# A change to a kernel

A Trainium2 kernel in raw Bass. Each change is traced through the code before it is run; then its result is given, and at the end why.

## The inputs

From the reference program:

~~~python
D_MODEL = 1024
BATCH = 1
SEQ = 512
DEPTH = 1
N_Q_HEADS = 8
N_KV_HEADS = 2
GROUP = N_Q_HEADS // N_KV_HEADS
HEAD_DIM = 64
ROT_DIM = HEAD_DIM // 4
ROPE_THETA = 500000.0
WINDOW = 128
ATTN_BLOCK = 128
ATTN_WIDTH = N_Q_HEADS * HEAD_DIM
KV_WIDTH = N_KV_HEADS * HEAD_DIM
HGRN_HEADS = 4
HGRN_KEY_DIM = 128
HGRN_VAL_DIM = 128
HGRN_KEY_WIDTH = HGRN_HEADS * HGRN_KEY_DIM
HGRN_WIDTH = HGRN_HEADS * HGRN_VAL_DIM
HGRN_CHUNK = 64
IN_SIZES = (ATTN_WIDTH, KV_WIDTH, KV_WIDTH,
            HGRN_KEY_WIDTH, HGRN_KEY_WIDTH, HGRN_WIDTH, HGRN_WIDTH,
            D_MODEL, D_MODEL)
IN_WIDTH = sum(IN_SIZES)
N_GROUPS = 4
EXPERTS_PER_GROUP = 8
N_EXPERTS = N_GROUPS * EXPERTS_PER_GROUP
TOP_K = 2
EXPERT_FF = 512
MOE_BLOCK = 128
NORM_EPS = 1e-6
CHUNK = 64
N_LEFT_CHUNKS = 8
BAND = (N_LEFT_CHUNKS + 1) * CHUNK
D_MIX = D_MODEL
D_ATTN = D_MIX // 2
N_HEADS = D_ATTN // HEAD_DIM
D_POOL = D_MIX - D_ATTN
POOL_WINDOWS = (2, 4, 8, 16)
N_POOL_GROUPS = len(POOL_WINDOWS)
def setup_inputs(seed=0):
    out = dict(first_inputs(seed))
    for name, value in second_inputs(seed + 1).items():
        if name != "x":
            out[name + "_2"] = value
    return out
def setup_inputs(seed=0):
    import zlib
    import numpy as np
    out = dict(_drawn_inputs(seed))
    spreads = {}
    factors = {'q_norm_w': 4.597,
     'k_norm_w': 7.335,
     'attn_sinks': 63.709,
     'hgrn_norm_w': 2.784,
     'b_router_group': 3.224,
     'q_norm_2': 7.971,
     'k_norm_2': 7.968}
    for name, (base, spread) in spreads.items():
        noise = np.random.default_rng([zlib.crc32(name.encode()), seed]).standard_normal(out[name].shape)
        drawn = base * np.exp(spread * noise) if base else spread * noise
        out[name] = __import__('jax').numpy.asarray(drawn.astype(out[name].dtype))
    for name, factor in factors.items():
        out[name] = (out[name] * factor).astype(out[name].dtype)
    return out
~~~

## The kernel

This version passes the check below. Parts that the changes do not touch are left out, as marked.

~~~python
from contextlib import ExitStack
import concourse.bass as bass
from concourse import mybir
ALU = mybir.AluOpType
ACT = mybir.ActivationFunctionType
AX = mybir.AxisListType
F32 = mybir.dt.float32
F32R = mybir.dt.float32r
I32 = mybir.dt.int32
U32 = mybir.dt.uint32
T, D, NB = 512, 1024, 4
EPS = 1e-6
WIN = 64
NE = 32
NP = NE // 2
GP = 2
# ... lines 17 to 31 left out
        self.sem, self.by, self.n, self.at, self.known = sem, by, 0, {}, False
# ... lines 33 to 35 left out
        assert self.known or key not in self.at, key
        self.at[key] = self.n
# ... lines 38 to 42 left out
        self.e, self.past = e, {}
    def wait_ge(self, sig, key):
        v = sig.value(key)
        if self.past.get(id(sig), 0) < v:
            self.past[id(sig)] = v
            self.e.wait_ge(sig.sem, v)
# ... lines 49 to 57 left out
        self.at = 0
        self.lo, self.hi = 0, 8
    def span(self, lo, hi):
        self.lo, self.hi, self.at = lo, hi, lo
# ... lines 62 to 69 left out
        self.at = b + n if b + n < self.hi else self.lo
# ... lines 71 to 79 left out
class Unit:
    def __init__(self, key, src, kc, n):
        self.key, self.src, self.kc, self.n = key, src, kc, n
        self.raw = self.hi = self.lo = self.slot = self.done = self.half = self.made = self.four = None
# ... lines 84 to 89 stand in the diff
        self.split = self.taken = 0
        self.spread, self.rounded = False, False
    def split_hi(self):
        self.steps.append(("hi", self.first + self.split))
        self.rounded = True
    def split_lo(self):
        self.steps.append(("lo", self.first + self.split))
        self.split += 1
        self.rounded = False
    def split_to(self, j):
        while self.split < min(j, len(self.units)):
            if self.units[self.split].four:
                u = self.first + self.split
# ... lines 103 to 106 left out
                self.split += 1
                self.rounded = False
                continue
            self.split_hi()
# ... lines 111 to 117 stand in the diff
        u = self.first + self.split
        if i == 0 and self.split < min(self.taken + 1, len(self.units)):
            self.steps.append(("hi", u, 0))
            self.rounded = True
        if i == 1 and self.rounded:
            self.steps.extend([("hi", u, 1), ("lo", u, 0)])
        if i == 2 and self.rounded:
            self.steps.append(("lo", u, 1))
            self.split += 1
            self.rounded = False
    def take(self, key):
        u = self.taken
        assert self.units[u].key == key, (self.units[u].key, key)
# ... lines 131 to 133 left out
def units(key, w, k0, k1, c0, c1):
# ... lines 135 to 139 left out
def make_plan_moe(I):
    plan = []
    for i in range(NP):
        for kind, name in (("g", "w_gate_experts"), ("u", "w_up_experts")):
            for h in range(2):
                for q in range(2):
                    w = I[name][0, 2 * i + q].rearrange("(p k) n -> p k n", k=8)
                    plan.append(Unit((kind, i, h), w[:, 4 * h:4 * h + 4, :], 4, FF))
        for h in range(2):
            for q in range(2):
                w = I["w_down_experts"][0, 2 * i + q].rearrange("(p k) n -> p k n", k=4)
                plan.append(Unit(("d", i, h), w[:, 2 * h:2 * h + 2, :], 2, D))
    return plan
FPARTS = [[(0, 512), (512, 1024)], [(1024, 1536), (1536, 2048)], [(2048, 2432), (2432, 2816)]]
NS = 2
class Four:
    def __init__(self, key, w11, w12, w21, w22, n):
# ... lines 157 to 172 stand in the diff
    wg, wu, wd = (I[f"{pre}_w_{n}_2"][0] for n in ("gate", "up", "down"))
    def rows(w, k, a, b):
        return w[k * 128:k * 128 + 512, a:b].rearrange("(k p) n -> p k n", p=128)
    def both(*a):
        q = units(*a)
        plan.extend(q)
        loads.extend(q)
    for w, m in (("g", wg), ("u", wu)):
        both((pre, w, 0, 0), m, 0, 8, *FPARTS[0][0])
    for what in SETS:
        key = (pre, *what)
        if what[0] == "gu":
# ... lines 185 to 231 left out
def dense_steps(S, feed, key, nu, nbk, order=None):
    for ui in range(nu):
# ... lines 234 to 245 left out
    for ui, i in order:
# ... lines 247 to 260 left out
def first_rows(S, feed):
    def split(u):
# ... lines 263 to 269 left out
    feed.split = 1
# ... lines 271 to 388 left out
        todo = [(h, lv) for h in range(4) for lv in range(8)]
# ... lines 390 to 439 left out
        at = S.index(("ev", ("wo", 0), i)) + 1
# ... lines 441 to 450 left out
        at = S.index(("ev", ("wo", 1), i)) + 1
        S[at:at] = follow[i]
def schedule_moe(S, loop):
# ... lines 454 to 484 left out
    for i in range(NP):
        g, more = i // GP, i // GP + 1 < NP // GP
# ... lines 487 to 503 left out
def schedule_opening(S, feed, tail):
    n = tail.index(next(q for q in tail if q[:3] == ("combine", NP - 1, 0)))
    at = tail.index(next(q for q in tail if q[:2] == ("down", NP - 1)))
    home = {(0, 0): 4, (0, 1): 5, (1, 0): 0, (1, 1): 1, (2, 0): 6, (2, 1): 7, (3, 0): 2, (3, 1): 3}
    u, key = feed.first, ("ffn1", "g", 0, 0)
# ... lines 509 to 512 left out
    own = len(S)
# ... lines 514 to 532 left out
    feed.split = 2
    done = tail[at:n] + [q for q in S[own:] if q[0] in ("down_part", "back", "added")]
# ... lines 535 to 537 left out
    key = (pre, "g", 0, 0)
# ... lines 539 to 541 left out
        for ui, i in [(1, b)] + rest:
# ... lines 543 to 545 left out
                S.extend([("ev", key, a), ("ev", key, b)] + turn_steps(pre, d, 4))
# ... lines 547 to 551 left out
        feed.taken = 2
    else:
        staged(S, feed, key, [(0, a), (0, b), (1, a), (1, b)] + rest,
               {(0, b): turn_steps(pre, c, 4), (1, a): turn_steps(pre, d, 6), (1, c): [("split", 3)]})
def schedule_ffn(S, feed, pre, order, name):
    first_gate_ffn(S, feed, pre, order)
    key = (pre, "u", 0, 0)
    for ui in range(2):
        u = feed.take(key)
        for j, i in enumerate(range(4) if ui else order):
            S.append(("mm", key, ui, i, u))
            if ui:
                S.append(("ev", key, i))
            elif j == 1:
                S.extend([("whole", pre, 0), ("whole", pre, 1)])
            elif j == 2:
# ... lines 568 to 607 stand in the diff
            S.extend(ahead if j == 0 else ())
            S.append(("seven", (pre, *what), j, u))
            feed.split_first()
            S.extend(behind[j])
    p = len(FPARTS) - 1
    key = (pre, "d", p, 0)
# ... lines 614 to 626 stand in the diff
    if name != "final":
        last[(0, 3)] = turn_steps(name, 0, 4)
        u = feed.first + feed.split
        last[(1, 2)] = [("turn_rows", name, 1, 6), ("hi", u, 0), ("hi", u, 1), ("lo", u, 0), ("lo", u, 1), ("turned", name, 1, 6)]
        del last[(1, 3)]
        feed.split += 2
    staged(S, feed, (pre, "d", p, 1), [(0, 0), (0, 1), (1, 0), (1, 1), (0, 2), (0, 3), (1, 2), (1, 3)], last)
    if name == "final":
        S.append(("normed", name, 3))
    else:
        S.extend([("hi", u + 1, 0), ("normed", name, 2), ("hi", u + 1, 1), ("normed", name, 3)])
def split_left(pre, p, w):
    return [("sum_hi", pre, p, w), ("sum_lo", pre, p, w)]
def schedule_mixer2(S, feed, p4, first4, next_feed):
# ... lines 641 to 665 left out
    def turned(n):
# ... lines 667 to 747 left out
        S.extend(norm_steps("ffn2", 3))
# ... lines 749 to 751 left out
        S.extend(norm_steps("ffn2", 2))
# ... lines 753 to 757 left out
    next_feed.split = 2
def program(nc, I, out):
# ... lines 760 to 765 left out
    def at(name, off, shape, dt=F32):
# ... lines 767 to 772 left out
    with ctx:
# ... lines 774 to 778 left out
        PS = ctx.enter_context(nc.psum_tensor("PS", [128, 8, 512], F32))
# ... lines 780 to 794 left out
        SM = at("SM", 19.25, [128, 184])
# ... lines 796 to 809 left out
        ws = SM[:, 140:148]
# ... lines 811 to 893 left out
        rows = {n: at(f"row_{n}", o, [128, D]) for n, o in (("n1", 88), ("ffn1", 92), ("n2", 104), ("ffn2", 108))}
# ... lines 895 to 899 left out
        XS3, XS2, XS4 = ([at(f"{n}{w}", o + 4 * i, [128, 4, 256], F32R)[:, :, :] for i, w in enumerate("hl")]
                         for n, o in (("XS3", 40), ("XS2", 32), ("XS4", 80)))
        X11, X12, X21, X22 = ([x[:, 4 * k:4 * k + 4, 256 * r:256 * r + 256] for x in (fxh, fxl)] for r, k in ((0, 0), (0, 1), (1, 0), (1, 1)))
        LB = [[at(f"LB{i}{w}", 108 + 8 * i + 4 * q, [128, 4, 256], F32R)[:, :, :] for q, w in enumerate("hl")] for i in range(3)]
        HF8 = at("HF8", 88, [128, 8, T])
# ... lines 905 to 911 stand in the diff
        RB = [at(f"RB{t}", (140, 20)[t], [128, 512]) for t in range(2)]
        xs2 = at("xs2", 32, [128, NB, D])
        xh2, xl2 = at("xh2", 48, [128, 8, T], F32R), at("xl2", 64, [128, 8, T], F32R)
        qn, kn, v2 = (at(n, 80 + 8 * i, [128, NB, 512]) for i, n in enumerate(("qn2", "kn2", "v2")))
# ... lines 916 to 923 left out
        S4 = at("S4", 21.75, [128, 32])
# ... lines 925 to 939 left out
        p_mm, a_ev, v_ev = sig("p_product"), sig("a_evicted"), sig("v_evicted")
# ... lines 941 to 943 left out
        a_sum, v_sum = sig("a_sum"), sig("v_sum")
# ... lines 945 to 968 left out
        def place_ffn(first, n, loads, at_raw, at_hl, at_fifth, own=()):
# ... lines 970 to 975 left out
            for j in range(n):
# ... lines 977 to 979 left out
                if j >= len(at_hl) and U[first + j - 2].half and u.n <= U[first + j - 2].n:
                    u.hl_first = [U[first + j - 2].half]
                if u.src is None:
                    u.raw = {"T2": u.four.t3, "T1": u.four.b11, "T4": u.four.b21}[u.made].raw
        def raw_ends(loads):
            return [raw_done([q for q in loads if q.raw is raw[r]][-1]) for r in range(4)]
        def place(first, n, raws, his, los, at_raw, at_hl):
            for j in range(n):
                u = U[first + j]
                r, h = j % len(raws), j % len(his)
                u.raw, u.hi, u.lo = raws[r], his[h], los[h]
                u.raw_free = at_raw[r] if j < len(raws) else split_events(first + j - len(raws))
# ... lines 992 to 998 stand in the diff
                ui = sum(1 for q in group[:j] if q.key == key)
                if group is not p2:
                    nbk = 4 if key[0][:3] != "ffn" or key[1] == "d" else 2
# ... lines 1002 to 1008 stand in the diff
        for j, u in enumerate(p4):
            u.done = (p_m2, ("wo2", 0, j // 2, j % 2))
        def ends(first, n, k, f):
# ... lines 1012 to 1017 left out
        moe_first = [hg_done + z_done, hg_done, hg_done + z_done + [(p_mm, (("ba", 1), 0, 3))], *r1, h1[0], h1[1], h1[0], h1[1],
# ... lines 1019 to 1036 left out
        before, experts, experts_again, after = [], [], [], []
# ... lines 1038 to 1045 left out
        n, done = schedule_opening(joint, feed3, experts_tail)
# ... lines 1047 to 1063 left out
        def x_ready(port, name, tb, c):
# ... lines 1065 to 1070 left out
            else:
                port.wait_ge(v_ev, (("ffn1" if name == "n2" else "ffn2", "d", 2, c), tb))
# ... lines 1073 to 1077 left out
        def operand(key):
            n = key[0]
            if n in ("ba", "bh"):
                xh, xl = (aTh, aTl) if n == "ba" else (hTh, hTl)
# ... lines 1082 to 1085 left out
            if n == "wo":
                def ready(port, k, i):
                    port.wait_ge(v_ev, ("mT", k))
# ... lines 1089 to 1091 left out
            if n in ("ffn1", "ffn2"):
                if key[1] == "d":
                    def ready(port, k, i):
                        port.wait_ge(v_ev, ("h", n, key[2], k // 3, i))
# ... lines 1096 to 1099 left out
        def left_ready(port, key, j):
            if key[1] == "s":
                port.wait_ge(v_sum, (SEVEN[j] + "l", key[0], key[2]))
            elif SEVEN[j][0] == "S":
                port.wait_ge(v_sum, (SEVEN[j] + "l", key[0], "x"))
        def at_set(key):
            return key[0], key[2], key[3]
# ... lines 1107 to 1116 left out
        def sp_program(sp):
# ... lines 1118 to 1141 left out
            for u in range(3, first3):
                for s, k in U[u].raw_free:
                    sp.wait_ge(s, k)
                load(u, d_w)
            yield None, {}
            for q in l3 + p4 + l5:
# ... lines 1148 to 1154 stand in the diff
                    sp.wait_ge(v_norm, ("final", "x", tb, c))
                    e.dma_start(out[0, tb * 128:tb * 128 + 128, c * 512:c * 512 + 512],
                                ot[:, tb, c * 512:c * 512 + 512]).then_inc(*d_out((tb, c)))
            sp.wait_ge(d_out, (NB - 1, 1))
            sp.wait_ge(d_z[0], 14)
            sp.wait_ge(d_z[1], 15)
        def sp_again(sp):
            e = sp.e
            for j, q in enumerate(p2):
                u = first_moe + j
                if j >= NU:
                    sp.wait_ge(again.p, p2[j - NU].key)
                dst = q.raw[:, 0:q.kc * q.n].rearrange("p (k n) -> p k n", k=q.kc)
                e.dma_start(dst, q.src).then_inc(*again.w[q.slot](u))
        def pool_program(pool):
            e = pool.e
            def z_load(c):
                pool.wait_ge(d_z[0], (10, 14)[c])
                pool.wait_ge(d_z[1], (11, 15)[c])
                if c == 0:
                    pool.wait_ge(p_mm, (("zb1",), 1, 3))
# ... lines 1176 to 1194 left out
            pool.wait_ge(p_mm, (("ffn1", "g", 0, 0), 1, 3))
# ... lines 1196 to 1199 left out
            def m2_bias():
# ... lines 1201 to 1205 left out
                pool.wait_ge(v_ev, (("ffn1", "d", 2, 1), 3))
# ... lines 1207 to 1210 left out
            def onto(t, src, key, f):
                dst = t.raw[:, 0:4 * t.n]
                e.dma_start(dst.rearrange("p (k n) -> p k n", k=4) if t is not f.b21 else dst, src, accum_op=ALU.add).then_inc(*d_T[key](f.key))
            def first_sum(f):
                pool.wait_ge(d_w[f.t3.slot], U.index(f.t3))
                onto(f.t3, f.b22.src, "T3", f)
            def seven(key, j, u):
                f = fours[key]
                nxt = SETS.index(key[1:]) + 1
                if j == 0:
                    if nxt == 1:
                        first_sum(f)
                    pool.wait_ge(v_lo, U.index(f.t3))
                    onto(f.t3, f.b11.src, "T2", f)
                elif j == 1:
                    pool.wait_ge(v_lo, U.index(f.b11))
                    onto(f.b11, f.t3.src, "T1", f)
                elif j == 2:
                    pool.wait_ge(v_lo, U.index(f.b21))
# ... lines 1230 to 1233 left out
                elif j == 6 and key == ("ffn1", "s", 1):
                    pool.wait_ge(v_sum, ("S3l", "ffn1", 1))
# ... lines 1236 to 1242 left out
        def pe_moe(pe, m, freed, todo):
            e = pe.e
            def taken(b):
                for s, k in freed.get(b, ()):
                    pe.wait_ge(s, k)
# ... lines 1248 to 1271 left out
            def gu(kind, i, h, b):
# ... lines 1273 to 1325 left out
        def pe_program(pe):
            e = pe.e
            freed = {}
            def taken(b):
                for s, k in freed.get(b, ()):
                    pe.wait_ge(s, k)
# ... lines 1332 to 1347 left out
            def turn_hidden(n, p, cut, tb, b):
                if (p, cut) == (0, 0):
                    src = sg4[tb]
                    pe.wait_ge(v_ev, ((n, "u", 0, 0), tb))
                else:
                    src = (SGT + RB)[tb]
                    pe.wait_ge(v_ev, (("ht", "hb")[tb // 2], n, p, cut, tb % 2))
# ... lines 1355 to 1358 left out
                freed[b] = [(v_ev, ("h", n, p, cut, tb))] if p == NS else [(a_ev, ("hT", n, p, cut, tb))]
            def seven(key, j, u):
                q = U[u]
                h, l = (x[:, 0:4 * q.n].rearrange("p (k n) -> p k n", k=4) for x in (q.hi, q.lo))
# ... lines 1363 to 1398 stand in the diff
                first = (u, 0) if u in halved else u
                pe.wait_ge(a_hi, first)
                pe.wait_ge(v_lo, first)
                b = q.kc if b is None else b
                if ui == 0 and a == 0:
# ... lines 1404 to 1406 left out
                k0 = 4 * ui
# ... lines 1408 to 1423 left out
                if b == q.kc:
                    x.then_inc(*p_mm((key, ui, i)))
            def ev(key, i):
# ... lines 1427 to 1477 left out
            def hg_products(h, lv, b):
                taken(b)
                if lv == 7:
                    pe.wait_ge(v_ev, (("qh",), h))
# ... lines 1482 to 1570 left out
            def m2_T(w, j, b):
# ... lines 1572 to 1644 left out
        def act_moe(act, m, todo):
# ... lines 1646 to 1657 left out
            def turn_h(i, b):
# ... lines 1659 to 1661 left out
                e.copy(HT[:, :, :].rearrange("p j f -> p (j f)"), PS[:, b, :]).then_inc(*m.a(("HT", i)))
            def down_part(i, b, h):
                if h == 0:
                    act.wait_ge(m.v, ("ws", i))
                    act.wait_ge(m.p, ("back", i - 1, 3, 1))
                act.wait_ge(m.p, ("d", i, h))
                e.activation(YH[:, h, :], PS[:, b + h, :], ACT.Copy, scale=ws[:, i % 8:i % 8 + 1]).then_inc(*m.a(("YH", i, h)))
            def down(i, b):
                if i == NP - 1 and not m.loop:
                    return
                act.wait_ge(m.v, ("ws", i))
                if i:
                    act.wait_ge(m.p, ("back", i - 1, 3, 1))
                for h in range(2):
                    act.wait_ge(m.p, ("d", i, h if i == NP - 1 else 1))
                    e.activation(YH[:, h, :], PS[:, b + h, :], ACT.Copy, scale=ws[:, i % 8:i % 8 + 1]).then_inc(*m.a(("YH", i, h)))
            todo.update({"cols": cols, "hidden": hidden, "turn_h": turn_h, "down": down, "down_part": down_part})
        def act_program(act):
            e = act.e
            def rounded(u, part=None):
# ... lines 1682 to 1684 left out
                if q.made:
                    act.wait_ge(d_T[q.made], q.four.key)
# ... lines 1687 to 1690 left out
                e.copy(q.hi[:, a:b], q.raw[:, a:b]).then_inc(*a_hi((u, 0) if part == 0 else u))
            def half(name, tb):
# ... lines 1693 to 1695 left out
            def normed(name, tb):
# ... lines 1697 to 1703 left out
            def turned(name, tb, b):
# ... lines 1705 to 1711 left out
            def turn_hidden(n, p, cut, tb, b):
# ... lines 1713 to 1716 left out
                if p == NS:
                    act.wait_ge(p_mm, ((n, "s", NS - 1), 6, 1))
                    e.copy(fth[:, 3 * cut:3 * cut + 3, t], v).then_inc(*a_ev(("hT", n, p, cut, tb)))
                    return
                old = p - 1 if p else "x"
                if cut and tb >= 2:
                    act.wait_ge(v_sum, ("A22l", n, old) if p else ("S1", n, old))
                else:
                    act.wait_ge(v_sum, ("S4l" if cut else ("S2l", "S1l")[tb // 2], n, old))
                    if not cut and not p:
                        act.wait_ge(v_sum, ("S2", n, old))
                e.copy(HF8[:, 4 * cut:4 * cut + 4, t], v).then_inc(*a_ev(("hT", n, p, cut, tb)))
            def sum_hi(n, p, w):
                if w[0] == "S":
                    act.wait_ge(v_sum, (w, n, p))
                else:
                    for tb in ((2, 3) if w == "A22" else (0, 1)):
                        act.wait_ge(a_ev, ("hT", n, p, 0 if w == "A11" else 1, tb))
                j = SEVEN.index(w)
                if p == "x":
                    h = LEFT_X[j][0]
                    if w == "S1":
                        act.wait_ge(p_mm, ((n, "u", 0, 0), 1, 3))
                    else:
                        act.wait_ge(p_mm, ((n, "g", 0, 0), 1, 3))
                else:
                    h = LEFT_H[j][0]
                    if j >= 3:
                        act.wait_ge(p_mm, ((n, "s", p), j - 3, 1))
                    elif p:
                        act.wait_ge(p_mm, ((n, "s", p - 1), (6, 4, 5)[j], 1))
                e.copy(h, FROM[w]).then_inc(*a_sum((w, n, p)))
            def R1(n, p, cut, t):
                old = set_before(n, p, cut)
                act.wait_ge(p_mm, ((n, "gu", p, cut), 1, t))
                if old:
                    act.wait_ge(v_ev, ("hb", n, *old, t))
                w = FPARTS[p][cut][1] - FPARTS[p][cut][0]
                e.copy(RA[t][:, 0:w], PS[:, t, 0:w]).then_inc(*a_ev(("R1", n, p, cut, t)))
            def R2(n, p, cut, t):
                old = set_before(n, p, cut)
                act.wait_ge(p_mm, ((n, "gu", p, cut), 3, t))
                if old:
# ... lines 1760 to 1770 stand in the diff
                if old:
                    act.wait_ge(p_norm, ("hT", n, *old, t))
                w = FPARTS[p][cut][1] - FPARTS[p][cut][0]
                e.activation(SGT[t][:, 0:w], RA[t][:, 0:w], ACT.Silu).then_inc(*a_ev(("sg", n, p, cut, t)))
            def gate_end(n, p, cut, t):
                act.wait_ge(v_ev, ("C21", n, p, cut, t))
                w = FPARTS[p][cut][1] - FPARTS[p][cut][0]
                e.activation(RB[t][:, 0:w], RB[t][:, 0:w], ACT.Silu).then_inc(*a_ev(("sgb", n, p, cut, t)))
            def table():
                e.activation(warm, ones[:, 0:1], ACT.Sqrt).then_inc(*a_norm("table"))
            def norm(name, tb):
                c = slice(tb, tb + 1)
# ... lines 1783 to 1800 left out
            def ev(key, i):
                n = key[0]
                if n in by_scalar or n in by_both or (n in ("ffn1", "ffn2") and key[1] == "g") or (n == "in2" and key[1] != 0):
                    act.wait_ge(p_mm, (key, 1, i))
                o = PS[:, i, :]
                done = (key, i)
                if n == "kv":
                    e.copy(qkn[:, i, 8:10, :].rearrange("p h d -> p (h d)"), PS[:, i, 0:128]).then_inc(*a_ev((key, i, "k")))
                    e.copy(vn[:, i, :], PS[:, i, 128:256]).then_inc(*a_ev(done))
# ... lines 1810 to 1813 left out
                elif n == "ih":
                    e.copy(vh[:, i, :], o).then_inc(*a_ev(done))
# ... lines 1816 to 1818 left out
                elif n in ZS:
# ... lines 1820 to 1823 left out
                    e.copy(stg[c % 2][:, :], o).then_inc(*a_ev(done))
                    act.wait_ge(a_ev, done)
                    e.dma_start(zsp[c, :, :], stg[c % 2][:, :]).then_inc(*d_z[c % 2](c))
                elif n == "bh":
                    c = key[1]
                    act.wait_ge(v_ev, ("m", c, i))
# ... lines 1830 to 1833 left out
                elif n == "in2" and key[1] == 1:
                    e.copy(kn[:, i, :], o).then_inc(*a_ev(done))
                elif n == "in2" and key[1] == 3:
                    e.copy(up[:, i, 16:16 + T], o).then_inc(*a_ev(done))
                elif n == "in2" and key[1] == 2:
                    e.copy(v2[:, i, :], o).then_inc(*a_ev(done))
            def at_square():
                act.wait_ge(v_ev, (("qa",), 3))
# ... lines 1842 to 1848 left out
            def at_qT(j, b):
                act.wait_ge(p_at, ("qT", j))
                e.copy(qT[:, j, :], PS[:, b, :]).then_inc(*a_at(("qT", j)))
            def at_kT(j, b):
                act.wait_ge(p_at, ("kT", j))
                e.copy(kT[:, j, :], PS[:, b, :]).then_inc(*a_at(("kT", j)))
# ... lines 1855 to 1902 left out
            def at_high():
                act.wait_ge(a_at, ("o", 7))
                act.wait_ge(p_at, ("val", 7))
                for c in range(4):
                    e.copy(aTh[:, c, :], attnT[:, c, :]).then_inc(*a_hg(("aT", c)))
            def hg_tail3(h, b):
# ... lines 1909 to 1911 left out
                e.copy(KN[:, :, :].rearrange("p c k -> p (c k)"), PS[:, b, 0:384]).then_inc(*a_hg(("KN", h)))
# ... lines 1913 to 1923 left out
            def hn_half(tb):
                act.wait_ge(v_ev, (("wo", 0), tb))
                e.activation(sqd[:, tb, :], x_sb[:, tb, 0:512], ACT.Square, accum_out=sh4[:, tb:tb + 1]).then_inc(*a_norm(("hn", "half", tb)))
            def norm_hn(tb):
                act.wait_ge(v_ev, (("wo", 1), tb))
# ... lines 1929 to 1931 left out
            def hn_turn(tb):
                act.wait_ge(p_rt, ("hnT", tb, 0))
                e.copy(hnT[:, 0:4, tb * 128:tb * 128 + 128], PS[:, 4 + 2 * (tb % 2), :].rearrange("p (c t) -> p c t", c=4)).then_inc(
# ... lines 1935 to 1957 left out
            def m2_norm(w):
                src, qs = (qn, kn)[w], QS2[:, 32 * w:32 * w + 32]
                for i in range(NB):
                    act.wait_ge(a_ev if w else v_ev, (("in2", w), i))
# ... lines 1962 to 1966 left out
            def m2_T(w, j, b):
# ... lines 1968 to 1970 left out
            def m2_exp(n):
# ... lines 1972 to 1978 left out
            def m2_turn(n, kb, b):
# ... lines 1980 to 1982 left out
                e.copy(P2[n % 2][kb][:, :, :].rearrange("p h q -> p (h q)"), PS[:, b, :]).then_inc(*a_m2(("P", n, kb)))
            def m2_values(n, b):
                qb, j = 3 - n // 2, n % 2
                q = slice(qb * 128, qb * 128 + 128)
                act.wait_ge(p_m2, ("val", n))
                act.wait_ge(p_mm, (("in2", 2), 1, 3))
                e.copy(a2h[:, 2 * j:2 * j + 2, q], PS[:, b, 0:256].rearrange("p (c q) -> p c q", c=2)).then_inc(*a_m2(("ah", n)))
            def m2_pooled(gi, b):
# ... lines 1991 to 1997 stand in the diff
                    todo[name](*a)
        def act_again(act):
            todo = {}
            act_moe(act, again, todo)
# ... lines 2002 to 2004 left out
        def dve_moe(dve, m, todo):
# ... lines 2006 to 2026 left out
            def slots_(i, b):
# ... lines 2028 to 2030 left out
                e.tensor_reduce(ws[:, i % 8:i % 8 + 1], PS[:, b, :], AX.X, ALU.add).then_inc(*m.v(("ws", i)))
# ... lines 2032 to 2040 left out
            def down_part(i, b, h):
                dve.wait_ge(m.v, ("ws", i))
# ... lines 2043 to 2045 left out
            def down(i, b):
                if i == NP - 1 and not m.loop:
                    return
                dve.wait_ge(m.v, ("ws", i))
# ... lines 2050 to 2062 left out
        def dve_program(dve):
# ... lines 2064 to 2073 left out
            def half(name, tb):
# ... lines 2075 to 2097 left out
            def normed(name, tb):
                rooted(name, tb)
                scaled(name, tb)
            def turned(name, tb, b):
# ... lines 2102 to 2107 left out
            def turn_hidden(n, p, cut, tb, b):
                if p == NS:
                    t = slice(tb * 128, tb * 128 + 128)
                    dve.wait_ge(a_ev, ("hT", n, p, cut, tb))
                    e.tensor_tensor(ftl[:, 3 * cut:3 * cut + 3, t], PS[:, b, 0:384].rearrange("p (k t) -> p k t", t=128),
                                    fth[:, 3 * cut:3 * cut + 3, t].bitcast(F32), ALU.subtract).then_inc(*v_ev(("h", n, p, cut, tb)))
            def whole(n, q):
# ... lines 2115 to 2117 left out
                e.tensor_tensor(HF8[:, k, :], fxh[:, k, :].bitcast(F32), fxl[:, k, :].bitcast(F32), ALU.add).then_inc(*v_sum(("whole", n, q)))
            def sum_(n, p, w):
                a11, a12, a21, a22 = (HF8[:, 4 * k:4 * k + 4, 256 * r:256 * r + 256] for r, k in ((0, 0), (0, 1), (1, 0), (1, 1)))
                done = v_sum((w, n, p))
                if p == "x":
                    dve.wait_ge(v_sum, ("whole", n, 1))
                else:
                    for tb in range(NB) if w == "S3" else (2, 3):
                        dve.wait_ge(a_ev, ("hT", n, p, 0 if w == "S3" else 1, tb))
                if w == "S3":
                    e.tensor_tensor(S3f[:, :, :], a11, a21, ALU.subtract).then_inc(*done)
                elif w == "S1":
                    e.tensor_tensor(a21, a22, a21, ALU.subtract).then_inc(*done)
                elif w == "S2":
                    dve.wait_ge(v_sum, ("S1", n, p))
                    e.scalar_tensor_tensor(out=a11, in0=a21, scalar=-1.0, in1=a11, op0=ALU.mult, op1=ALU.subtract).then_inc(*done)
                else:
                    dve.wait_ge(v_sum, ("S2", n, p))
                    e.scalar_tensor_tensor(out=a12, in0=a12, scalar=-1.0, in1=a11, op0=ALU.mult, op1=ALU.subtract).then_inc(*done)
            def sum_lo(n, p, w):
                h, l = (LEFT_X if p == "x" else LEFT_H)[SEVEN.index(w)]
                dve.wait_ge(a_sum, (w, n, p))
# ... lines 2140 to 2158 stand in the diff
            def hidden_end(n, p, cut, t):
                f = slice(0, FPARTS[p][cut][1] - FPARTS[p][cut][0])
                dve.wait_ge(a_ev, ("sgb", n, p, cut, t))
                dve.wait_ge(v_ev, ("C22", n, p, cut, t))
                e.scalar_tensor_tensor(out=RB[t][:, f], in0=RA[t][:, f], scalar=-1.0, in1=RB[t][:, f], op0=ALU.mult,
                                       op1=ALU.mult).then_inc(*v_ev(("hb", n, p, cut, t)))
            def seven_x(n, p, pr, t):
                r, c = QUARTER[pr]
                v = x_sb[:, 2 * r + t, c * 512:c * 512 + 512]
                dve.wait_ge(p_mm, ((n, "s", p), pr, t))
                if x_before(n, p, pr, t):
                    dve.wait_ge(v_sum, x_before(n, p, pr, t))
                e.scalar_tensor_tensor(out=v, in0=PS[:, BANK[pr] + t, :], scalar=-0.5 if c else 0.5, in1=v, op0=ALU.mult,
                                       op1=ALU.add).then_inc(*v_sum(("x", n, p, pr, t)))
# ... lines 2173 to 2184 left out
            def rope():
# ... lines 2186 to 2191 left out
                e.tensor_scalar(KF[:, :, :], ANG[:, :, :], 0.15915494309189535, None, ALU.mult).then_inc(*v_at("turns"))
                dve.wait_ge(v_at, "turns")
# ... lines 2194 to 2229 left out
            def ev(key, i):
# ... lines 2231 to 2233 left out
                if n in by_both:
                    v = (qh if n == "qh" else gs)[:, i, :]
                    dve.wait_ge(a_ev, done)
                    e.scalar_tensor_tensor(out=v, in0=v, scalar=1.0, in1=o, op0=ALU.add, op1=ALU.mult).then_inc(*v_ev(done))
                elif n == "qa":
                    dve.wait_ge(p_mm, (key, 1, i))
                    e.tensor_copy(qkn[:, i, 0:8, :].rearrange("p h d -> p (h d)"), o).then_inc(*v_ev(done))
                elif n == "ba":
                    c = key[1]
                    z = zr[c][2 * i]
                    dve.wait_ge(p_mm, (key, 0, i))
                    dve.wait_ge(a_ev, ("z", c, 2 * i))
                    e.scalar_tensor_tensor(out=z, in0=z, scalar=1.0, in1=o, op0=ALU.add, op1=ALU.mult).then_inc(*v_ev(done))
                elif n == "bh":
                    c = key[1]
                    z0, z1 = zr[c][2 * i], zr[c][2 * i + 1]
                    dve.wait_ge(p_mm, (key, 0, i))
                    dve.wait_ge(a_ev, ("z", c, 2 * i + 1))
                    e.scalar_tensor_tensor(out=z1, in0=z1, scalar=1.0, in1=o, op0=ALU.add, op1=ALU.mult).then_inc(*v_ev(done))
                    dve.wait_ge(v_ev, done)
                    dve.wait_ge(v_ev, (("ba", c), i))
                    e.tensor_tensor(z0, z0, z1, ALU.add).then_inc(*v_ev(("m", c, i)))
# ... lines 2256 to 2552 left out
            def m2_norm(w):
# ... lines 2554 to 2677 left out
        def run(e, name, whole, over):
            port = Port(e)
            for go_on, state in whole(port):
                port.wait_ge(v_rt, "P")
                r = e.value_load(PI[0:1, 0:1], min_val=0, max_val=T // WIN)
                counts, past, kept = [(s, s.n) for s in sigs], dict(port.past), dict(state)
# ... lines 2684 to 2789 left out
~~~

## The check

Each version is built for the chip and then run in the instruction-level simulator with its race detector on. The run must end, and the outputs must be finite and agree with the reference within bounds. A version can fail by a data race, a semaphore race, a deadlock, NaN or inf, wrong values, a read of memory that it has not written, or a refusal by the build. The simulator fills memory that was never written with NaN and refuses most reads of bytes that still belong to an earlier tile.

## Change 1, to the kernel above

~~~diff
--- before.py
+++ after.py
@@ -84,6 +84,7 @@
         self.last = False
         self.raw_free, self.hl_free, self.lo_free = [], [], []
         self.hl_first = None
+        self.by_halves = False
 class Feed:
     def __init__(self, steps, units, first, ahead):
         self.steps, self.units, self.first, self.nh = steps, units, first, ahead
@@ -111,7 +112,7 @@
             self.split_lo()
     def split_first(self):
         u = self.first + self.split
-        if self.split < len(self.units) and self.units[self.split].four:
+        if self.split < len(self.units) and self.units[self.split].four and self.units[self.split - 2].by_halves:
             self.steps.extend([("hi", u, 0), ("lo", u, 0)])
             self.rounded = True
     def ahead(self, i):
@@ -157,16 +158,17 @@
         def unit(src, made=None):
             q = Unit(key, src, 4, n)
             q.four, q.made = self, made
+            q.by_halves = key[1] == "gu"
             return q
         self.key = key
         self.t3, self.b11, self.b21, self.b22 = unit(w12, "T3"), unit(w11), unit(w21), unit(w22)
         self.t2, self.t1, self.t4 = (unit(None, t) for t in ("T2", "T1", "T4"))
         self.loads = [self.t3, self.b11, self.b21, self.b22]
-        self.plan = [self.t3, self.b11, self.b21, self.t2, self.t1, self.b22, self.t4]
-SEVEN = ("S3", "A11", "A12", "S2", "S1", "S4", "A22")
-BANK = (4, 0, 2, 0, 0, 0, 4)
-PAST = {3: 1, 4: 3, 5: 4, 6: 0}
-QUARTER = [(1, 1), (0, 0), (0, 0), (1, 0), (1, 1), (0, 1), (1, 0)]
+        self.plan = [self.t3, self.b11, self.b21, self.t2, self.t1, self.t4, self.b22]
+SEVEN = ("S3", "A11", "A12", "S2", "S1", "A22", "S4")
+BANK = (4, 0, 2, 0, 0, 4, 0)
+PAST = {3: 1, 4: 3, 5: 0, 6: 4}
+QUARTER = [(1, 1), (0, 0), (0, 0), (1, 0), (1, 1), (1, 0), (0, 1)]
 SETS = [("gu", 0, 1), ("s", 0), ("gu", 1, 0), ("gu", 1, 1), ("s", 1), ("gu", 2, 0), ("gu", 2, 1)]
 def make_plan_ffn(I, pre):
     plan, loads, fours = [], [], {}
@@ -568,40 +570,39 @@
                 S.extend([("sum", pre, "x", "S3")] + split_left(pre, "x", "S3"))
     def turns(p, cut, blocks):
         return [("turn_hidden", pre, p, cut, tb, 6 + tb % 2) for tb in blocks]
+    def gates(w, at):
+        return [(w, pre, *at, t) for t in range(2)]
     past = None
     for what in SETS:
         behind = {j: [] for j in range(7)}
         ahead = []
         if past:
-            ahead = turns(*past, (0, 1))
-            behind[0] = [(w, pre, *past, t) for w in ("sgb", "hb") for t in range(2)]
+            ahead = turns(*past, (2, 3))
+            behind[0] = gates("ht", past) + turns(*past, (0, 1))
         if what[0] == "gu":
             p, cut = what[1:]
-            own = {1: ("R1",), 2: ("C11",), 3: ("sg", "R2"), 4: ("R4", "C22"), 5: ("ht",), 6: ("C21",)}
+            own = {1: ("R1",), 2: ("C11",), 3: ("R2", "sg", "R0"), 4: ("C22",), 5: ("C21", "sgb"), 6: ("hb",)}
             for j, ws in own.items():
-                behind[j].extend((w, pre, p, cut, t) for w in ws for t in range(2))
-            if past:
-                behind[0].extend(turns(*past, (2, 3)))
+                for w in ws:
+                    behind[j].extend(gates(w, (p, cut)))
             if (p, cut) == (0, 1):
                 behind[0].extend([("sum", pre, "x", "S1"), ("sum", pre, "x", "S2")] + split_left(pre, "x", "S2"))
                 behind[1].extend(split_left(pre, "x", "S1") + [("sum", pre, "x", "S4")])
                 behind[2].extend(split_left(pre, "x", "S4") + turns(0, 0, (0, 1)))
                 behind[3].extend(turns(0, 0, (2, 3)))
             if p < NS and cut:
-                j = 2 if p else 4
-                behind[j].extend([("sum", pre, p, "S3")] + split_left(pre, p, "S3"))
-                behind[j + 1].extend(split_left(pre, p, "A11"))
+                behind[4].extend([("sum", pre, p, "S3")] + split_left(pre, p, "S3"))
+                behind[5].extend(split_left(pre, p, "A11"))
             past = (p, cut)
         else:
             p = what[1]
-            behind[0].extend(split_left(pre, p, "A12") + turns(*past, (2, 3)))
-            behind[1].extend([("sum", pre, p, "S1"), ("sum", pre, p, "S2")] + split_left(pre, p, "S2"))
-            behind[2].extend(split_left(pre, p, "S1"))
-            behind[3].append(("sum", pre, p, "S4"))
-            behind[4].extend(split_left(pre, p, "S4"))
-            behind[5].extend(split_left(pre, p, "A22"))
-            for j, js in ((1, (1,)), (2, (0,)), (3, (3,)), (4, (4,)), (5, (5, 2)), (6, (6,))):
+            behind[0].extend([("sum", pre, p, "S1"), ("sum", pre, p, "S2")])
+            for j, ws in ((1, ("A12", "S2")), (2, ("S1",)), (3, ("A22",)), (4, ("S4",))):
+                for w in ws:
+                    behind[j].extend(split_left(pre, p, w))
+            for j, js in ((1, (1,)), (2, (0,)), (3, (3,)), (4, (4,)), (5, (5,)), (6, (2, 6))):
                 behind[j].extend(("seven_x", pre, p, q, t) for q in js for t in range(2))
+            behind[2].append(("sum", pre, p, "S4"))
             past = None
         for j in range(7):
             u = feed.take((pre, *what))
@@ -614,13 +615,13 @@
     for ui in range(2):
         u = feed.take(key)
         if ui == 0:
-            S.extend(turns(*past, (0, 1)))
-        for i in range(4):
+            S.extend(turns(*past, (2, 3)))
+        for i in range(4) if ui else (2, 3, 0, 1):
             S.append(("mm", key, ui, i, u))
             if ui:
                 S.append(("ev", key, i))
-            elif i == 1:
-                S.extend([(w, pre, *past, t) for w in ("sgb", "hb") for t in range(2)] + turns(*past, (2, 3)))
+            elif i == 3:
+                S.extend(gates("ht", past) + turns(*past, (0, 1)))
     feed.split_to(feed.taken + 2)
     last = {(0, 1): [("half", name, tb) for tb in range(NB)], (1, 1): [("normed", name, 0)], (0, 2): [("normed", name, 1)],
             (1, 3): [("normed", name, 2)]}
@@ -905,7 +906,7 @@
         S3f = at("S3f", 104, [128, 4, 256])
         FROM = {"S3": S3f[:, :, :], "S2": HF8[:, 0:4, 0:256], "S1": HF8[:, 0:4, 256:512], "S4": HF8[:, 4:8, 0:256], "A11": HF8[:, 0:4, 0:256],
                 "A12": HF8[:, 4:8, 0:256], "A22": HF8[:, 4:8, 256:512]}
-        LEFT_X = [XS3, X11, X12, XS2, X21, XS4, X22]
+        LEFT_X = [XS3, X11, X12, XS2, X21, X22, XS4]
         LEFT_H = [LB[i] for i in (0, 1, 2, 0, 1, 2, 0)]
         SGT = [at(f"SGT{t}", 132 + 2 * t, [128, 512]) for t in range(2)]
         RA = [at(f"RA{t}", 136 + 2 * t, [128, 512]) for t in range(2)]
@@ -992,7 +993,8 @@
                 u.hl_free = at_hl[h] if j < len(his) else [U[first + j - len(his)].done]
         for f in fours.values():
             for j, q in enumerate(f.plan):
-                q.half = (p_mm, (f.key, j, "half"))
+                if q.by_halves:
+                    q.half = (p_mm, (f.key, j, "half"))
         for group, first, n in ((p1, 0, len(p1)), (p2, first_moe, len(p2)), (p3, first3, len(p3)), (p5, first5, len(p5))):
             for j in range(n):
                 key = group[j].key
@@ -1002,7 +1004,8 @@
                     if key[0][:3] == "ffn" and key[1] in ("g", "u"):
                         nbk = (FPARTS[key[2]][key[3]][1] - FPARTS[key[2]][key[3]][0]) // 128
                     group[j].last = key not in [q.key for q in group[j + 1:]]
-                    group[j].done = (p_mm, (key, ui, 0 if key[0] == "ffn2" and key[1:] in (("g", 0, 0), ("u", 0, 0)) and not (key[1] == "u" and ui) else nbk - 1))
+                    group[j].done = (p_mm, (key, ui, 0 if key[0] == "ffn2" and key[1:] in (("g", 0, 0), ("u", 0, 0)) and not (key[1] == "u" and ui) else
+                                             1 if key[1:] == ("d", 2, 0) and ui == 0 else nbk - 1))
         main, again = Moe("", False), Moe("l_", True)
         for u in p2:
             u.done = (main.p, ("d", NP - 1, 1) if u.key[:2] == ("d", NP - 1) else u.key)
@@ -1148,7 +1151,7 @@
                 for s, k in q.raw_free:
                     sp.wait_ge(s, k)
                 load(U.index(q), d_w)
-            sp.wait_ge(p_mm, (("ffn2", "gu", 2, 1), 5, 1))
+            sp.wait_ge(p_mm, (("ffn2", "gu", 2, 1), 6, 1))
             e.dma_start(FNB[:, :], I["final_norm_2"].partition_broadcast(128)[:, 0, :]).then_inc(*d_late(0))
             for tb in range(NB):
                 for c in range(2):
@@ -1363,36 +1366,36 @@
                 xh, xl = (LEFT_H if key[1] == "s" else LEFT_X)[j]
                 more = j in PAST
                 left_ready(pe, key, j)
-                for half in range(2):
+                by_halves = key[1] == "gu"
+                for half, t in ((0, 0), (0, 1), (1, 0), (1, 1)) if by_halves else ((0, 0), (1, 0), (0, 1), (1, 1)):
+                    b = BANK[j] + t
                     pe.wait_ge(a_hi, u if half else (u, 0))
                     pe.wait_ge(v_lo, u if half else (u, 0))
-                    for t in range(2):
-                        b = BANK[j] + t
-                        if not half:
-                            if not more:
-                                taken(b)
-                            elif key[1] == "s":
-                                pe.wait_ge(v_sum, ("x", key[0], key[2], PAST[j], t))
-                            elif j == 6:
-                                pe.wait_ge(v_ev, ("C22", *at_set(key), t))
-                            else:
-                                pe.wait_ge(a_ev, ({3: "R1", 4: "R2", 5: "R4"}[j], *at_set(key), t))
-                        c = slice(t * 128, t * 128 + 128)
-                        o = PS[:, b, 0:q.n]
-                        for k in (2 * half, 2 * half + 1):
-                            e.matmul(o, xh[:, k, c], h[:, k, :], start=k == 0 and not more, stop=False, skip_group_check=more)
-                            e.matmul(o, xh[:, k, c], l[:, k, :], start=False, stop=False, skip_group_check=more)
-                            x = e.matmul(o, xl[:, k, c], h[:, k, :], start=False, stop=k == 3, skip_group_check=more)
-                        if half:
-                            x.then_inc(*p_mm((key, j, t)))
-                        elif t:
-                            x.then_inc(*p_mm((key, j, "half")))
+                    if not half:
+                        if not more:
+                            taken(b)
+                        elif key[1] == "s":
+                            pe.wait_ge(v_sum, ("x", key[0], key[2], PAST[j], t))
+                        elif j == 6:
+                            pe.wait_ge(v_ev, ("C22", *at_set(key), t))
+                        else:
+                            pe.wait_ge(a_ev, ({3: "R1", 4: "R2", 5: "R0"}[j], *at_set(key), t))
+                    c = slice(t * 128, t * 128 + 128)
+                    o = PS[:, b, 0:q.n]
+                    for k in (2 * half, 2 * half + 1):
+                        e.matmul(o, xh[:, k, c], h[:, k, :], start=k == 0 and not more, stop=False, skip_group_check=more)
+                        e.matmul(o, xh[:, k, c], l[:, k, :], start=False, stop=False, skip_group_check=more)
+                        x = e.matmul(o, xl[:, k, c], h[:, k, :], start=False, stop=k == 3, skip_group_check=more)
+                    if half:
+                        x.then_inc(*p_mm((key, j, t)))
+                    elif t and by_halves:
+                        x.then_inc(*p_mm((key, j, "half")))
                 for t in range(2):
                     b = BANK[j] + t
                     if key[1] == "s":
                         freed[b] = [(v_sum, ("x", key[0], key[2], j, t))]
                     elif j in (2, 5, 6):
-                        freed[b] = [(v_ev, ({2: "C11", 5: "ht", 6: "C21"}[j], *at_set(key), t))]
+                        freed[b] = [(v_ev, ({2: "C11", 5: "C21", 6: "ht"}[j], *at_set(key), t))]
             def mm(key, ui, i, u, a=0, b=None):
                 q = U[u]
                 xh, xl, still, ready = operand(key)
@@ -1760,11 +1763,11 @@
                     act.wait_ge(p_norm, ("hT", n, *old, 2 + t))
                 w = FPARTS[p][cut][1] - FPARTS[p][cut][0]
                 e.copy(RB[t][:, 0:w], PS[:, t, 0:w]).then_inc(*a_ev(("R2", n, p, cut, t)))
-            def R4(n, p, cut, t):
-                act.wait_ge(p_mm, ((n, "gu", p, cut), 4, t))
+            def R0(n, p, cut, t):
+                act.wait_ge(p_mm, ((n, "gu", p, cut), 0, t))
                 act.wait_ge(a_ev, ("sg", n, p, cut, t))
                 w = FPARTS[p][cut][1] - FPARTS[p][cut][0]
-                e.copy(RA[t][:, 0:w], PS[:, t, 0:w]).then_inc(*a_ev(("R4", n, p, cut, t)))
+                e.copy(RA[t][:, 0:w], PS[:, 4 + t, 0:w]).then_inc(*a_ev(("R0", n, p, cut, t)))
             def gate_top(n, p, cut, t):
                 old = set_before(n, p, cut)
                 act.wait_ge(v_ev, ("C11", n, p, cut, t))
@@ -1991,7 +1994,7 @@
                 act.wait_ge(p_m2, ("pool", gi))
                 act.wait_ge(p_mm, (("in2", 2), 1, 3))
                 e.activation(pTh[:, gi, :], PS[:, b, :], ACT.Copy, scale=psc[:, gi:gi + 1]).then_inc(*a_m2(("pTh", gi)))
-            todo = {"sum_hi": sum_hi, "R1": R1, "R2": R2, "R4": R4, "sg": gate_top, "sgb": gate_end, "half": half, "normed": normed, "turned": turned, "turn_hidden": turn_hidden, "ev": ev, "m2_norm": m2_norm, "m2_T": m2_T, "m2_exp": m2_exp,
+            todo = {"sum_hi": sum_hi, "R1": R1, "R2": R2, "R0": R0, "sg": gate_top, "sgb": gate_end, "half": half, "normed": normed, "turned": turned, "turn_hidden": turn_hidden, "ev": ev, "m2_norm": m2_norm, "m2_T": m2_T, "m2_exp": m2_exp,
                     "m2_turn": m2_turn, "m2_values": m2_values, "m2_pooled": m2_pooled, "hi": todo["hi"]}
             for name, *a in after:
                 if name in todo:
@@ -2140,19 +2143,19 @@
                 e.tensor_tensor(l, FROM[w], h.bitcast(F32), ALU.subtract).then_inc(*v_sum((w + "l", n, p)))
             def summed(w, j, n, p, cut, t):
                 f = slice(0, FPARTS[p][cut][1] - FPARTS[p][cut][0])
-                r, b = {"C11": (RA, 2), "C22": (RA, 4), "C21": (RB, 4)}[w]
+                r, b = {"C11": (RA, 2), "C22": (RA, 0), "C21": (RB, 4)}[w]
                 dve.wait_ge(p_mm, ((n, "gu", p, cut), j, t))
-                dve.wait_ge(a_ev, ({"C11": "R1", "C22": "R4", "C21": "R2"}[w], n, p, cut, t))
+                dve.wait_ge(a_ev, ({"C11": "R1", "C22": "R0", "C21": "R2"}[w], n, p, cut, t))
                 e.tensor_tensor(r[t][:, f], r[t][:, f], PS[:, b + t, f], ALU.add).then_inc(*v_ev((w, n, p, cut, t)))
             def C11(*a):
                 summed("C11", 2, *a)
             def C22(*a):
-                summed("C22", 0, *a)
+                summed("C22", 4, *a)
             def C21(*a):
-                summed("C21", 6, *a)
+                summed("C21", 5, *a)
             def hidden_top(n, p, cut, t):
                 f = slice(0, FPARTS[p][cut][1] - FPARTS[p][cut][0])
-                dve.wait_ge(p_mm, ((n, "gu", p, cut), 5, t))
+                dve.wait_ge(p_mm, ((n, "gu", p, cut), 6, t))
                 dve.wait_ge(a_ev, ("sg", n, p, cut, t))
                 e.scalar_tensor_tensor(out=SGT[t][:, f], in0=PS[:, t, f], scalar=-1.0, in1=SGT[t][:, f], op0=ALU.mult,
                                        op1=ALU.mult).then_inc(*v_ev(("ht", n, p, cut, t)))
~~~

### Trace

1. The hunks, in diff order.
   - `Unit.by_halves`: new flag, false by default.
   - `split_first`: asks also that unit `split - 2` is by halves.
   - `Four`: `gu` units are by halves; the plan ends `t4, b22`. `SEVEN`, `BANK`, `PAST`, `QUARTER` swap entries 5 and 6.
   - `schedule_ffn`: turns 2,3 go first, `R4` becomes `R0`, and sums and splits of left parts move. The first down part runs blocks 2,3,0,1.
   - `LEFT_X`: X22 and XS4 swap.
   - `q.half` is set only for `gu`; `done` of `("d",2,0)` unit 0 becomes block 1.
   - SP waits on product 6 before FNB.
   - PE `seven`: new loop order, waits and `freed` keys.
   - ACT `R0`; DVE `summed`, `C22`, `C21`, `hidden_top`.

2. Do weights and left parts still pair? The plan is T3,B11,B21,T2,T1,T4,B22. `SEVEN` is S3,A11,A12,S2,S1,A22,S4. The old pairs were (S4,B22) and (A22,T4); these are unchanged. `LEFT_X[5]=X22`, `LEFT_X[6]=XS4` match. `LEFT_H` gives A22 LB[2] and S4 LB[0].

3. LB reuse in an `s` set. `sum_hi` waits for product `j - 3`: A22 (j=5) for product 2, the last user of LB2, and S4 (j=6) for product 3, the last user of LB0. For p=1, `(6, 4, 5)[j]` still names the last users of LB0, LB1 and LB2. A22 is emitted in `behind[3]` and S4 in `behind[4]`, both after the products they wait for. Closed.

4. Gate/up sums. Bank 4 after j=0 holds M(S3). Bank 0 holds A11 at j=1, plus S2 at j=3, plus S1 at j=4.
   - `R0` copies `PS[:, 4 + t]` to RA. `C22` adds bank 0 after j=4: A11+S2+S1+S3, the same total as before.
   - j=5 adds A22 onto bank 4, and `C21` is RB (A11+S2) plus bank 4. This is the old C21.
   - j=6 adds S4 onto bank 0, and `ht` reads bank 0 after 6. Values match.

5. Are the banks guarded? j=4 waits `R2`; j=5 waits `R0`, so bank 4 is read before it is extended; j=6 waits `("C22", ...)`, so bank 0 is read first. The next set's j=0 takes bank 4 with `C21`, and its j=1 takes bank 0 with `ht`. `ht` is emitted in `behind[0]`, before seven j=1. ACT reading bank 4 and PE writing bank 0 are in different banks. Closed.

6. RA and RB. `R0` waits `("sg", ...)`, the reader of RA. `C22` waits `R0`; `hb` waits `C22` and `sgb`; the next `R1` waits `hb`. `R2` waits `p_norm` of turn `2 + t`, which reads RB. `sg` overwrites SGT after `p_norm` of turn `t`, now the later turn, issued in `behind[0]` while `sg` is in `behind[3]`. No cycle: j=4 needs only `R2`, first in `behind[3]`.

7. The `s` set. j=5 waits `("x",…,0,t)`, emitted in `behind[2]`; j=6 waits x of 4, in `behind[4]`; j=3 waits x of 1; j=4 waits x of 3. Bank 2 is freed by x of 2, now in `behind[6]`, before the next set. `QUARTER` sends 5 to (1,0) and 6 to (0,1), as the products require. `x_before` is left out; whether it follows `QUARTER` is not shown.

8. PE order in `s`: (half,t) = (0,0),(1,0),(0,1),(1,1). Each bank starts with k=0 in half 0 and ends with k=3. Banks 4 and 5 are separate accumulation groups. The `half` key is incremented only for `gu`, and `q.half` exists only there. `hl_first` tests `.half`, so no missing key is sought. Closed.

9. `split_first` at boundaries. `s` unit 0 looks at `gu` unit 5, by halves, so its first part goes early. With a predecessor in `s`, the unit waits for whole `done` at a later `split_to`. A split of unit j+2 waits for product j, already issued before unit j+2 is needed. No cycle is seen.

10. Hidden turns now run 2,3 then 0,1. Sum `S1` waits `hT` of 2,3 (A22). Sum `S4` waits only for 2,3 and reads A12, written by turns 0,1. Is that unordered? `sum_lo` of A12 precedes it on DVE and waits `a_sum("A12")`, and that ACT copy waited on turns 0,1. Covered. Sum `S2` overwrites A11: it waits `v_sum("S1")`, counted after `A11l` from the previous set. Covered.

11. Sum `S4` overwrites A12 in place. The ACT read of A12 is covered by `a_sum`. The DVE read is `A12l` in `behind[1]`, now after S1 and S2, so `dve.wait_ge(v_sum, ("S2", n, p))` no longer covers it. Among the instructions between them are `S2l`, the x updates of 1 and 0, and `S1l`. Their waits are on `a_sum`, on products 0 and 1 and, by `x_before`, on earlier x updates, and none of these needs `A12l`. So the pair rests on the Vector queue alone: an earlier read, a later write. The Trainium skill (VectorE, the DRAIN) has the next operation start only after the pipe empties, unless it is not held, and warns of stale read-after-write; this pair is the opposite hazard, and five or more DVE instructions separate the two. On that engine the read is likely finished. Whether the detector demands a semaphore here is not shown; `R0` does wait for `sg` in a similar case, so the doubt stays.

12. Turns overwriting HF8. `(0,1)` blocks 2,3 wait `v_sum("S1", n, "x")`, the reader of that quarter. Blocks 0,1 wait `S4l`. For p=1, cut 0, block 0 waits `S2l`, and ACT has already passed `sum_hi` of S4, which waited for sum S4, the last reader of A11. Closed.

13. Down part 2,0: turns 2,3, `mm` 2 and 3, then `ht` and turns 0,1, then `mm` 0 and 1. Banks 2,3 need `C11`; banks 0,1 need `ht`, emitted ahead. The last block is 1, which `done` names. The second unit still runs 0 to 3. Closed.

14. Pool sums. T4 is made in B21's raw after `v_lo` of B21 at j=2 and is needed at j=5. `u.raw` maps T4 to `b21.raw` independently of plan position. The rest of that branch and `raw_done` are left out.

15. Weighing. No certain fault is found. The riskiest new access is sum `S4` over A12 after `A12l`, left to the Vector engine's own order rather than a semaphore; if it fails, it would be a data race. `x_before` is a smaller doubt. The regrouped sums, bank guards and key names all agree, so the forecast is a pass.

Verdict before the run: it passes the check (chance of passing: 64 in 100).

### Result

The version passed the check. It also gave the right result on a Trainium2 chip.

## Why change 1 passed

A near version read memory that it had not written, or went out of bounds:

~~~text
RuntimeError: Attempt to read data for sbuf tensor XS4h_185 (id: 142) accessed memory that's potentially conflicting with
  - hi_b_72 (line 773, 
~~~

From that version to this one:

~~~diff
--- before.py
+++ after.py
@@ -907,5 +907,5 @@
         FROM = {"S3": S3f[:, :, :], "S2": HF8[:, 0:4, 0:256], "S1": HF8[:, 0:4, 256:512], "S4": HF8[:, 4:8, 0:256], "A11": HF8[:, 0:4, 0:256],
                 "A12": HF8[:, 4:8, 0:256], "A22": HF8[:, 4:8, 256:512]}
-        LEFT_X = [XS3, X11, X12, XS2, X21, XS4, X22]
+        LEFT_X = [XS3, X11, X12, XS2, X21, X22, XS4]
         LEFT_H = [LB[i] for i in (0, 1, 2, 0, 1, 2, 0)]
         SGT = [at(f"SGT{t}", 132 + 2 * t, [128, 512]) for t in range(2)]
~~~

The easiest place to break is the pairing by position. `SEVEN` now has "A22" at 5 and "S4" at 6, and three users index by it. PE takes `(LEFT_H if key[1] == "s" else LEFT_X)[j]`. `sum_hi` and `sum_lo` find their place with `SEVEN.index(w)`. `left_ready` waits for `"x"` parts only when `SEVEN[j][0] == "S"`. `LEFT_X = [XS3, X11, X12, XS2, X21, X22, XS4]` keeps all three in step: product 5 reads X22 and product 6 reads XS4 after "S4l".

The near version kept XS4 at 5. There `sum_hi` and `sum_lo` of "S4" write `LEFT_X[6]`, which is X22, so these printed writers leave XS4 unwritten. Product 5 reads XS4 with no wait from `left_ready`. The message names `XS4h_185` as read while its bytes conflict with `hi_b_72`, an earlier tensor. The reader is likely the PE product; the message as printed does not name it. The rule that such bytes may not be read is the check's own.

The sums agree too. `C22` joins R0 (S3) with A11+S2+S1 in bank 0, and `C21` joins RB (A11+S2) with S3+A22 in bank 4. The version also gave the right result on a Trainium2 chip.

The trace in hindsight. The forecast was right. Step 2 decided it: "`LEFT_X[5]=X22`, `LEFT_X[6]=XS4` match" is the pairing whose absence broke the near version, though the last step named another access as the riskiest. Step 11's doubt, sum "S4" overwriting A12 after "A12l" with at least six DVE instructions between them, is settled only so far as the detector raised nothing and this chip run was right; that is no general rule for such pairs. Step 7 left `x_before` open and step 14 left `raw_done` and part of the Pool branch open; those lines remain unseen, and the pass shows no failure from them."}

To carry over. When a change reorders a name list that is indexed by position, check each parallel list and each wait that picks by the same index, so that the buffer read at a position is the one its named writer fills.
